# Gated token mixer followed by a product-key expert feed-forward layer

A Trainium2 kernel in raw Bass, and a series of changes to it. Each change is traced through the code, then its result is given.

Weight tiles stream through four slots: SP loads `w_raw`, ACT rounds it to `w_hi`, DVE subtracts to get `w_lo`, and PE multiplies into `bank[b]`, with `raw_loaded`, `hi_done`, `lo_done`, `job_done` and `bank_free` tracking the tiles. After the mixer, DVE's `retrieve` ranks product-key scores for two chunks of tokens at a time while PE and ACT finish the query tiles and run the expert tiles of U through `u_tile` and `gelu_tile`. The gates and key indices are transposed into `e1_t`, `e2_t` and `gate_t`, and six rounds of one-hot products build the gate table in `g_dram` for the 384 dense tokens. The first 128 tokens take their expert rows by gather instead. Buffers of different phases share SBUF addresses through `MemoryMap`, and semaphores alone order the engines.

## The inputs

The reference program's inputs, by name, type and shape:

~~~text
x: float32 [1, 512, 1024]
norm_mix_g: float32 [1, 1024]
w_in: float32 [1, 1024, 6144]
conv_w: float32 [1, 3, 1024]
w_conv_out: float32 [1, 1024, 1024]
pool_w: float32 [1, 4, 256, 256]
pool_scale: float32 [1, 1024]
w_pool_out: float32 [1, 1024, 1024]
w_out: float32 [1, 1024, 1024]
norm_ffn_g: float32 [1, 1024]
w_query: float32 [1, 1024, 2048]
sub_keys: float32 [1, 8, 2, 128, 128]
expert_u: float32 [1, 16384, 1024]
expert_v: float32 [1, 16384, 1024]
norm_final_g: float32 [1024]
~~~

## The kernel

This version passes the check below. Parts that the changes do not touch are left out, as marked.

~~~python
from contextlib import ExitStack
import numpy as np
import concourse.bass as bass
import concourse.mybir as mybir
F32, F32R, U32 = mybir.dt.float32, mybir.dt.float32r, mybir.dt.uint32
ALU, ACT, AX = mybir.AluOpType, mybir.ActivationFunctionType, mybir.AxisListType
P = 128
T = 512
D = 1024
NB = D // P
TAPS = 3
WINDOWS = (2, 4, 8, 16)
PAD = max(WINDOWS)
HEADS = 8
TOPK = 16
KEYS = 128
HALVES = 2 * HEADS
CHUNKS = T // P
UNITS = CHUNKS * HEADS
EPS = 1e-6
SLOTS = 4
LOWEST = -3.4028234663852886e38
N_IN, N_POOL = 4 * NB, len(WINDOWS)
AT_POOL = N_IN
AT_GATE = AT_POOL + N_POOL
AT_OUT = AT_GATE + 4 * NB
AT_QUERY = AT_OUT + NB
AT_U = AT_QUERY + HALVES
AT_V = AT_U + KEYS
N_TILES = AT_V + KEYS
GT = P
DT = T - GT
DENSE = slice(GT, T)
PAIRS = HEADS * TOPK
ROW_SLOTS = 4
TOP_A, LOW_B = 4, 4
WIDE = TOP_A * TOPK
CANDS = WIDE + (TOPK - TOP_A) * LOW_B
TOPK_STEPS = UNITS // 2 - 3
ONEHOT_AT = TOPK_STEPS + 2
ROUND = 2
TOKENS_PER_ROUND = 64
ROUNDS = DT // TOKENS_PER_ROUND
PLAIN_AT = ONEHOT_AT + ROUND * ROUNDS
U_STEPS = KEYS // SLOTS
TOKENS_PER_GROUP = 4
GROUPS_PER_ROUND = TOKENS_PER_ROUND // TOKENS_PER_GROUP
ROWS_ONEHOT = 2 * 8
ROWS_OF_ROUND = (1, 2) * SLOTS
ROWS_PLAIN = ROWS_ONEHOT + ROUNDS * sum(ROWS_OF_ROUND)
PIECE = 32
N_PIECES = DT // PIECE
USES_GATE = NB
USES_OUT = USES_GATE + NB
USES_QUERY = USES_OUT + NB // SLOTS
USES_U = USES_QUERY + HALVES // SLOTS
USES_V = USES_U + U_STEPS
COL_G_MIX, COL_G_FFN, COL_G_FIN, COL_SCALE, COL_CONV = 0, 8, 16, 24, 32
COL_INV = COL_CONV + TAPS * NB
N_PARAMS = COL_INV + PAD
def ds(i, n=1):
    return bass.ds(i, n)
class MemoryMap:
    def __init__(self, nc, at):
        self.nc, self.at = nc, at
    def __call__(self, name, shape, dtype=F32):
        size = 4 * int(np.prod(shape[1:]))
        tensor = self.nc.alloc_sbuf_tensor_at(name, shape, dtype, offset=self.at)
        self.at += (size + 31) // 32 * 32
        return tensor
class Chain:
    def __init__(self, engine, sem):
        self.engine, self.sem, self.count, self.base = engine, sem, 0, 0
    def enter(self, i, per_pass):
        self.start, self.per_pass, self.count = self.base + self.count, per_pass, 0
        self.base = i * per_pass + self.start
    def leave(self, passes):
        assert self.count == self.per_pass, (self.count, self.per_pass)
        self.base, self.count = self.start + passes * self.per_pass, 0
    def did(self, instruction):
        instruction.then_inc(self.sem, 1)
        self.count += 1
    def wait(self):
        self.engine.wait_ge(self.sem, self.base + self.count)
    def hold(self, carrier):
        self.wait()
        self.engine.sem_inc(carrier, 1)
def build(nc, x_t, params_d, w_in_d, pool_d, gate_d, w_out_d, query_d, keys_d, u_d, v_d, u_rows, out_d,
          act_dram, g_dram):
    ctx = ExitStack()
    with ctx:
# ... lines 92 to 103 left out
        iota_key = fixed("iota_key", [P, KEYS])
        iota_rank = fixed("iota_rank", [P, TOPK], U32)
        params = fixed("params", [P, N_PARAMS])
        front = MemoryMap(nc, fixed.at)
        u_hi = front("u_hi", [P, NB, T], F32R)
        u_lo = front("u_lo", [P, NB, T], F32R)
        mix_hi = front("mix_hi", [P, NB, T], F32R)
        mix_lo = front("mix_lo", [P, NB, T], F32R)
        in_loop = MemoryMap(nc, front.at)
        c_sb = in_loop("c_sb", [P, T])
        z_pad = in_loop("z_pad", [P, TAPS - 1 + T])
# ... lines 115 to 120 left out
        mixed_f = in_loop("mixed_f", [P, T])
        gate_loop = MemoryMap(nc, front.at)
        merged_hi = gate_loop("merged_hi", [P, NB, T], F32R)
        merged_lo = gate_loop("merged_lo", [P, NB, T], F32R)
        sig_a = gate_loop("sig_a", [P, T])
        sig_b = gate_loop("sig_b", [P, T])
        peer = MemoryMap(nc, fixed.at)
        keys_t = peer("keys_t", [P, HALVES, KEYS])
        q_sb = peer("q_sb", [P, SLOTS, T])
        scores = peer("scores", [P, CHUNKS, HALVES, KEYS])
        rest = MemoryMap(nc, peer.at)
        act_out = rest("act_out", [P, SLOTS, DT])
        e1_t = rest("e1_t", [P, DT])
        e2_t = rest("e2_t", [P, DT])
        gate_t = rest("gate_t", [P, DT])
        best = rest("best", [P, CHUNKS, HEADS, TOPK])
        e1 = rest("e1", [P, CHUNKS, HEADS, TOPK])
        e2 = rest("e2", [P, CHUNKS, HEADS, TOPK])
        denom = rest("denom", [P, CHUNKS, HEADS])
        expert = rest("expert", [P, 2 * PAIRS + ROW_SLOTS], U32)
        row_index = rest("row_index", [P, ROW_SLOTS], U32)
        rows = rest("rows", [P, ROW_SLOTS, D])
        x_tok = rest("x_tok", [P, D])
        after_topk = MemoryMap(nc, rest.at)
        out_tok = after_topk("out_tok", [P, D])
        dots = after_topk("dots", [P, PAIRS])
        top_v = rest("top_v", [P, 2, 2, TOPK])
        top_i = rest("top_i", [P, 2, 2, TOPK], U32)
        less = rest("less", [P, 4, KEYS])
        cand = rest("cand", [P, 2, CANDS])
        cand_less = rest("cand_less", [P, 2, CANDS])
        keyed = rest("keyed", [P, 4, KEYS])
        top_c = rest("top_c", [P, 2, TOPK])
        pos = rest("pos", [P, 2, TOPK], U32)
        rank = rest("rank", [P, 2, 2, TOPK], U32)
        place = rest("place", [P, 4, 2, TOPK], U32)
        found = rest("found", [P, 2, 2, TOPK, TOPK])
        assert rest.at <= nc.sbuf_usable_end and gate_loop.at <= nc.sbuf_usable_end
        g_build = MemoryMap(nc, fixed.at)
        oh1 = g_build("oh1", [P, SLOTS, TOKENS_PER_GROUP, KEYS])
        oh2 = g_build("oh2", [P, SLOTS, TOKENS_PER_GROUP, KEYS])
        g_sb = g_build("g_sb", [P, 2, KEYS, PIECE])
        assert g_build.at <= peer.at
        v_part = MemoryMap(nc, fixed.at)
        act_in = v_part("act_in", [P, SLOTS, DT])
        g_in = v_part("g_in", [P, N_PIECES, SLOTS, PIECE])
        a_f = v_part("a_f", [P, 2, DT])
        a_hi = v_part("a_hi", [P, SLOTS, DT], F32R)
        a_lo = v_part("a_lo", [P, SLOTS, DT], F32R)
        assert v_part.at <= peer.at
        out_sb = MemoryMap(nc, fixed.at)("out_sb", [P, NB, T])
        bank = [ctx.enter_context(nc.psum_tensor(f"bank{b}", [P, T], F32)) for b in range(8)]
        def sem(name):
            return ctx.enter_context(nc.semaphore(name))
# ... lines 175 to 198 left out
        shifted, exp_ready, gates_ready = sem("shifted"), sem("exp_ready"), sem("gates_ready")
        turned, turned_copied = sem("turned"), sem("turned_copied")
        gaps_ready = sem("gaps_ready")
        oh1_ready = sem("oh1_ready")
# ... lines 203 to 223 left out
        def _(sp):
            def load_raw(source, k, n, slot):
                if not isinstance(n, int) or n >= SLOTS:
                    sp.wait_ge(lo_done, n - SLOTS + 1)
                sp.dma_start(w_raw[:, slot, :], source[ds(k), :, :].rearrange("o p d -> (o p) d")
                             ).then_inc(raw_loaded[slot], 16)
            def load_all(source, first, count, start=0):
                with sp.Fori(start // SLOTS, count // SLOTS) as i:
                    for b in range(SLOTS):
                        load_raw(source, SLOTS * i + b, SLOTS * i + (first + b), b)
# ... lines 234 to 251 left out
            def load_v_group(g):
                for b in range(SLOTS):
                    load_raw(v_d, SLOTS * g + b, SLOTS * g + (AT_V + b), b)
                    if not isinstance(g, int):
                        sp.wait_ge(af_ready, SLOTS * g + (b - SLOTS + 1))
                    sp.wait_ge(act_stored[b], 16 * g + 16)
                    sp.dma_start(act_in[:, b, :], act_dram[ds(SLOTS * g + b), :, :].rearrange("o p t -> (o p) t")
                                 ).then_inc(act_loaded[b], 16)
                    if b == 0:
                        if not isinstance(g, int):
                            sp.wait_ge(af_ready, SLOTS * g)
                        sp.dma_start(g_in[:], g_dram[:, :, ds(SLOTS * g, SLOTS), :]).then_inc(g_loaded, 16)
# ... lines 264 to 271 left out
        def _(pool):
# ... lines 273 to 275 left out
            pool.memset(ident[:], 0.0).then_inc(consts, 1)
            pool.iota(iota_rank[:], pattern=[[1, TOPK]], base=0, channel_multiplier=0).then_inc(consts, 1)
            pool.iota(iota_key[:], pattern=[[1, KEYS]], base=0, channel_multiplier=0,
                      allow_small_or_imprecise_dtypes=True).then_inc(consts, 1)
# ... lines 280 to 282 left out
            def gather(table, r, slot):
                pool.wait_ge(rows_used, r + 1)
                pool.sem_inc(wait_carried, 1)
                pool.indirect_dma_start(out=rows[:, slot, :], out_offset=None,
                                        in_=table.rearrange("a p d -> (a p) d"),
                                        in_offset=bass.IndirectOffsetOnAxis(ap=row_index[:, slot:slot + 1], axis=0)
                                        ).then_inc(rows_loaded[slot], 16)
# ... lines 290 to 294 left out
        def _(act):
            def root(count):
                act.wait_ge(var_ready, count)
                act.activation(scratch[:, 0, :], row_stat[:], ACT.Sqrt).then_inc(root_ready, 1)
            def split_weight(n, slot, times):
                act.wait_ge(raw_loaded[slot], 16 * times)
                if not isinstance(n, int) or n >= SLOTS:
                    act.wait_ge(job_done, n - SLOTS + 1)
                act.activation(w_hi[:, slot, :], w_raw[:, slot, :], ACT.Copy).then_inc(hi_done, 1)
            def norm_hi(base):
                for j in range(NB):
                    act.wait_ge(xn_f, base + j + 1)
                    act.activation(xn_hi[:, j, :], scratch[:, j % 2, :], ACT.Copy).then_inc(xn_h, 1)
# ... lines 308 to 360 left out
                def copy_scores(b):
                    act.wait_ge(scored, SLOTS * i + (b + 1))
                    act.activation(scores[:, :, ds(SLOTS * i + b), :].rearrange("p c o n -> p c (o n)"),
                                   bank[4 + b][:].rearrange("p (c n) -> p c n", c=CHUNKS),
                                   ACT.Copy).then_inc(scores_ready, 1)
# ... lines 366 to 372 left out
            for k in range(2):
                act.wait_ge(x_turned, k + 1)
                act.activation(x_tok[:, k * T:(k + 1) * T], bank[4 + k][:], ACT.Copy).then_inc(x_tok_ready, 1)
            def gelu_tile(step, b):
                act.wait_ge(job_done, SLOTS * step + (AT_U + b + 1))
                if not isinstance(step, int) or step > 0:
                    act.wait_ge(act_stored[b], 16 * step)
                act.activation(act_out[:, b, :], bank[b][:, DENSE], ACT.Gelu).then_inc(act_ready, 1)
                split_weight(SLOTS * step + (AT_U + SLOTS + b), b, step + (AT_U // SLOTS + 2))
                act.wait_ge(act_ready, SLOTS * step + (b + 1))
                at = act_dram[SLOTS * step + b, :, :] if isinstance(step, int) else \
                    act_dram[ds(SLOTS * step + b), :, :].rearrange("o p t -> (o p) t")
                act.dma_start(at, act_out[:, b, :]).then_inc(act_stored[b], 16)
            key_gap = lambda q: scratch[:, q % 2, :].rearrange("p (t n) -> p t n", n=KEYS)
            def one_hots(s, q):
                if q >= GROUPS_PER_ROUND:
                    s, q = s + 1, q - GROUPS_PER_ROUND
                group = GROUPS_PER_ROUND * s + q
                act.wait_ge(onehots_used, group + 1)
                if not isinstance(group, int) or group >= 2:
                    act.wait_ge(oh1_ready, group - 1)
                for t in range(TOKENS_PER_GROUP):
                    last = act.activation(key_gap(q)[:, t, :], iota_key[:], ACT.Abs, scale=-1.0,
                                          bias=e1_t[:, ds(TOKENS_PER_GROUP * group + t)])
                last.then_inc(gaps_ready, 1)
                act.wait_ge(gaps_ready, group + 1)
                act.activation(oh1[:, q % SLOTS, :, :], key_gap(q), ACT.Relu, scale=-1.0,
                               bias=ones[:, 0:1]).then_inc(oh1_ready, 1)
            def copy_g(s, q):
                k, t = q // 8, TOKENS_PER_GROUP * (q % 8)
                if q % 8 == 0 and (not isinstance(s, int) or s > 0):
                    act.wait_ge(g_stored[k], 16 * s)
                act.wait_ge(onehots_used, GROUPS_PER_ROUND * s + (SLOTS + q + 1))
                act.activation(g_sb[:, k, :, t:t + TOKENS_PER_GROUP].rearrange("p e t -> p t e"),
                               bank[4 + q % SLOTS][:].rearrange("p (t e) -> p t e", e=KEYS),
                               ACT.Copy).then_inc(g_copied, 1)
            def store_g(s, k):
                act.wait_ge(g_copied, GROUPS_PER_ROUND * s + (SLOTS + 8 * (k + 1)))
                act.dma_start(g_dram[:, ds(2 * s + k), :, :].rearrange("p o e t -> p (o e) t"),
                              g_sb[:, k, :, :]).then_inc(g_stored[k], 16)
            def g_round(s, last=False):
                for b in range(ROUND * SLOTS):
                    gelu_tile(ROUND * s + (ONEHOT_AT + b // SLOTS), b % SLOTS)
                    for q in (2 * b, 2 * b + 1):
                        if not last or q + 2 < GROUPS_PER_ROUND:
                            one_hots(s, q + 2)
                        copy_g(s, q)
                    if b % SLOTS == SLOTS - 1:
                        store_g(s, b // SLOTS)
            for b in range(SLOTS):
                gelu_tile(0, b)
            with act.Fori(1, TOPK_STEPS + 1) as step:
                for b in range(SLOTS):
                    gelu_tile(step, b)
            act.wait_ge(shifted, 1)
            act.activation(best[:], best[:], ACT.Exp).then_inc(exp_ready, 1)
            for b in range(SLOTS // 2):
                gelu_tile(TOPK_STEPS + 1, b)
            for k, turned_to in enumerate((e1_t, e2_t, gate_t)):
                act.wait_ge(turned, k + 1)
                act.activation(turned_to[:], bank[4 + k][:, 0:DT], ACT.Copy).then_inc(turned_copied, 1)
            act.sem_inc(g_copied, SLOTS)
            act.wait_ge(turned_copied, 1)
            for b in range(SLOTS // 2, SLOTS):
                gelu_tile(TOPK_STEPS + 1, b)
                one_hots(0, b - SLOTS // 2)
            g_round(0)
            with act.Fori(1, ROUNDS - 1) as s:
                g_round(s)
            g_round(ROUNDS - 1, last=True)
            with act.Fori(PLAIN_AT, U_STEPS - 1) as step:
                for b in range(SLOTS):
                    gelu_tile(step, b)
            def split_a(m, b):
                act.wait_ge(af_ready, m + 1)
                act.activation(a_hi[:, b, :], a_f[:, b % 2, :], ACT.Copy).then_inc(ah_ready, 1)
            for b in range(SLOTS):
                gelu_tile(U_STEPS - 1, b)
                split_a(b, b)
            act.wait_ge(rows_used, ROW_SLOTS + PAIRS)
            act.activation(dots[:], dots[:], ACT.Gelu).then_inc(dots_gelu, 1)
            with act.Fori(1, KEYS // SLOTS) as g:
                for b in range(SLOTS):
                    split_weight(SLOTS * g + (AT_V + b), b, g + (AT_V // SLOTS + 1))
# ... lines 457 to 464 left out
        def _(pe):
            def k_block(tensor, slot, k):
                return tensor[:, slot, k * P:(k + 1) * P]
            def tile_product(n, b, uses, act_hi, act_lo, parts=None, base=0, tokens=slice(0, T)):
                pe.wait_ge(lo_done, n + 1)
                pe.wait_ge(bank_free[b], uses)
                for k in range(NB):
                    if parts is not None:
                        pe.wait_ge(parts, base + k + 1)
                    hi, lo = k_block(w_hi, b, k), k_block(w_lo, b, k)
                    out = bank[b][:, tokens]
                    pe.matmul(out, hi, act_hi[:, k, tokens], start=k == 0, stop=False)
                    pe.matmul(out, hi, act_lo[:, k, tokens], start=False, stop=False)
                    last = pe.matmul(out, lo, act_hi[:, k, tokens], start=False, stop=k == NB - 1)
                last.then_inc(job_done, 1)
            pe.wait_ge(consts, 7)
            for j in range(NB):
                pe.wait_ge(squared, j + 1)
                pe.matmul(bank[4][:], ones[:], scratch[:, j % 2, :], start=j == 0, stop=j == NB - 1
                          ).then_inc(summed, 1)
            with pe.Fori(0, NB) as i:
                for b in range(SLOTS):
                    tile_product(SLOTS * i + b, b, i + 1, xn_hi, xn_lo, xn_l if b == 0 else None)
            pe.wait_ge(pl_ready, NB)
            for g in range(N_POOL):
# ... lines 490 to 500 left out
                last.then_inc(job_done, 1)
            with pe.Fori(0, NB) as i:
                for b, (a_h, a_l) in enumerate(((xn_hi, xn_lo), (xn_hi, xn_lo), (u_hi, u_lo), (mix_hi, mix_lo))):
                    if b == 2:
                        pe.wait_ge(ul_ready, NB)
                        pe.wait_ge(ml_ready, NB)
                    tile_product(SLOTS * i + (AT_GATE + b), b, i + (USES_GATE + 1), a_h, a_l)
            with pe.Fori(0, NB // SLOTS) as i:
                for b in range(SLOTS):
                    tile_product(SLOTS * i + (AT_OUT + b), b, i + (USES_OUT + 1), merged_hi, merged_lo,
# ... lines 511 to 513 left out
            pe.wait_ge(keys_loaded, 16)
            with pe.Fori(0, HALVES // SLOTS) as i:
                def score(b):
                    pe.wait_ge(q_ready, SLOTS * i + (b + 1))
                    for c in range(CHUNKS):
                        last = pe.matmul(bank[4 + b][:, c * KEYS:(c + 1) * KEYS], q_sb[:, b, c * P:(c + 1) * P],
                                         keys_t[:, ds(SLOTS * i + b), :].rearrange("p o n -> p (o n)"),
                                         start=True, stop=True)
                    last.then_inc(scored, 1)
                for b in range(SLOTS):
                    tile_product(SLOTS * i + (AT_QUERY + b), b, i + (USES_QUERY + 1), xn_hi, xn_lo,
                                 xn_l if b == 0 else None, NB)
                    if b >= 1:
                        score(b - 1)
                score(SLOTS - 1)
            pe.wait_ge(scores_ready, HALVES)
            pe.wait_ge(ident_ready, 1)
            for k in range(2):
                for j in range(4 * k, 4 * k + 4):
                    at = bank[4 + k][:, (j - 4 * k) * P:(j - 4 * k + 1) * P]
                    pe.matmul(at, xn_hi[:, j, 0:GT], ident_r[:], start=True, stop=False)
                    last = pe.matmul(at, xn_lo[:, j, 0:GT], ident_r[:], start=False, stop=True)
                last.then_inc(x_turned, 1)
            def u_tile(step, b):
                tile_product(SLOTS * step + (AT_U + b), b, step + (USES_U + 1), xn_hi, xn_lo, tokens=DENSE)
            with pe.Fori(0, ONEHOT_AT - 1) as step:
                for b in range(SLOTS):
                    u_tile(step, b)
            for b in range(SLOTS // 2):
                u_tile(ONEHOT_AT - 1, b)
            pe.wait_ge(x_tok_ready, 2)
            pe.wait_ge(gates_ready, 1)
            for k, tensor in enumerate((e1, e2, best)):
                for c in range(1, CHUNKS):
                    last = pe.transpose(bank[4 + k][:, (c - 1) * P:c * P],
                                        tensor[:, c, :, :].rearrange("p h r -> p (h r)"), ident[:])
                last.then_inc(turned, 1)
            for b in range(SLOTS // 2, SLOTS):
                u_tile(ONEHOT_AT - 1, b)
            pe.sem_inc(onehots_used, SLOTS)
            with pe.Fori(0, ROUNDS) as s:
                for b in range(ROUND * SLOTS):
                    u_tile(ROUND * s + (ONEHOT_AT + b // SLOTS), b % SLOTS)
                    for q in (2 * b, 2 * b + 1):
                        pe.wait_ge(oh1_ready, GROUPS_PER_ROUND * s + (q + 1))
                        pe.wait_ge(oh2_ready, GROUPS_PER_ROUND * s + (q + 1))
                        pe.wait_ge(g_copied, GROUPS_PER_ROUND * s + (q + 1))
                        for t in range(TOKENS_PER_GROUP):
                            last = pe.matmul(bank[4 + q % SLOTS][:, t * KEYS:(t + 1) * KEYS],
                                             oh1[:, q % SLOTS, t, :], oh2[:, q % SLOTS, t, :],
                                             start=True, stop=True)
                        last.then_inc(onehots_used, 1)
            with pe.Fori(PLAIN_AT, U_STEPS) as step:
                for b in range(SLOTS):
                    u_tile(step, b)
            def v_tile(g, b, first=False, final=False):
                pe.wait_ge(lo_done, SLOTS * g + (AT_V + b + 1))
                pe.wait_ge(al_ready, SLOTS * g + (b + 1))
                for j in range(NB):
                    if first and j < SLOTS:
                        pe.wait_ge(bank_free[j], USES_V + 1)
                    hi, lo = k_block(w_hi, b, j), k_block(w_lo, b, j)
                    out = bank[j][:, DENSE]
                    pe.matmul(out, hi, a_hi[:, b, :], start=first, stop=False)
                    pe.matmul(out, hi, a_lo[:, b, :], start=False, stop=False)
                    last = pe.matmul(out, lo, a_hi[:, b, :], start=False, stop=final)
                last.then_inc(job_done, 1)
            pe.wait_ge(g_copied, SLOTS + DT // TOKENS_PER_GROUP)
            for b in range(SLOTS):
                v_tile(0, b, first=b == 0)
            with pe.Fori(1, KEYS // SLOTS - 1) as g:
                for b in range(SLOTS):
                    v_tile(g, b)
# ... lines 587 to 596 left out
        def _(dve):
            chain = Chain(dve, dve_step)
            norms = [0]
            def split_weight(n, slot):
                dve.wait_ge(hi_done, n + 1)
                dve.tensor_tensor(w_lo[:, slot, :], w_raw[:, slot, :], w_hi[:, slot, :].bitcast(F32),
                                  ALU.subtract).then_inc(lo_done, 1)
            def inverse_rms(source):
                dve.tensor_scalar(row_stat[:], source, 1.0 / D, EPS, ALU.mult, ALU.add).then_inc(var_ready, 1)
                norms[0] += 1
                dve.wait_ge(root_ready, norms[0])
# ... lines 608 to 618 left out
            def norm_apply(base, gain_col):
                def lo(j):
                    dve.wait_ge(xn_h, base + j + 1)
                    dve.tensor_tensor(xn_lo[:, j, :], scratch[:, j % 2, :], xn_hi[:, j, :].bitcast(F32),
                                      ALU.subtract).then_inc(xn_l, 1)
                for j in range(NB):
                    if j >= 2:
                        dve.wait_ge(xn_l, base + j - 1)
                    dve.scalar_tensor_tensor(scratch[:, j % 2, :], h_t[:, j, :],
                                             params[:, gain_col + j:gain_col + j + 1], row_stat[:],
                                             ALU.mult, ALU.mult).then_inc(xn_f, 1)
                    if j >= 1:
                        lo(j - 1)
# ... lines 632 to 643 left out
            def in_block(i, window):
# ... lines 645 to 681 left out
                chain.wait()
                dve.tensor_tensor(u_f[:], bank[3][:], conv[:, 0, :], ALU.mult).then_inc(uf_ready, 1)
                split_weight(SLOTS * i + 7, 3)
                dve.wait_ge(uh_ready, i + 1)
# ... lines 686 to 700 left out
            with dve.Fori(0, NB) as i:
# ... lines 702 to 706 left out
                for b, sig in ((2, sig_a), (3, sig_b)):
# ... lines 708 to 711 left out
                    dve.sem_inc(bank_free[b], 1)
                dve.tensor_tensor(scratch[:, 0, :], sig_a[:], sig_b[:], ALU.add).then_inc(gf_ready, 1)
                dve.wait_ge(gh_ready, i + 1)
                dve.tensor_tensor(merged_lo[:, ds(i), :], scratch[:, 0, :], merged_hi[:, ds(i), :].bitcast(F32),
                                  ALU.subtract).then_inc(gl_ready, 1)
            chain.leave(NB)
            chain.did(dve.memset(row_stat[:], 0.0))
            with dve.Fori(0, NB // SLOTS) as i:
                chain.enter(i, SLOTS)
                for b in range(SLOTS):
                    block_j = h_t[:, ds(SLOTS * i + b), :].rearrange("p o t -> p (o t)")
                    dve.wait_ge(job_done, SLOTS * i + (AT_OUT + b + 1))
                    dve.tensor_tensor(block_j, bank[b][:], block_j, ALU.add).then_inc(h_ready, 1)
                    split_weight(SLOTS * i + (AT_OUT + SLOTS + b), b)
                    dve.wait_ge(squared, SLOTS * i + (NB + b + 1))
                    dve.sem_inc(bank_free[b], 1)
                    chain.wait()
                    chain.did(dve.tensor_tensor(row_stat[:], row_stat[:], scratch[:, b % 2, :], ALU.add))
            chain.leave(NB // SLOTS)
            chain.wait()
# ... lines 732 to 734 left out
            norm_apply(NB, COL_G_FFN)
            def u_split(step, b):
                dve.wait_ge(act_ready, SLOTS * step + (b + 1))
                dve.sem_inc(bank_free[b], 1)
                split_weight(SLOTS * step + (AT_U + SLOTS + b), b)
            def retrieve(h, c, split):
                halves = [(k, k // 2, k % 2) for k in range(4)]
                row = lambda k: keyed[:, k, :]
                chain.did(dve.tensor_copy(keyed[:].rearrange("p (u h) n -> p u h n", u=2),
                                          scores[:, c:c + 2, ds(2 * h, 2), :]))
                chain.hold(held)
                for k, u, half in halves:
                    chain.did(dve.max(top_v[:, u, half, 0:8], row(k)))
                chain.hold(held)
                for k, u, half in halves:
                    chain.did(dve.max_index(top_i[:, u, half, 0:8], top_v[:, u, half, 0:8], row(k)))
                    chain.did(dve.match_replace(less[:, k, :], top_v[:, u, half, 0:8], row(k), LOWEST))
                split(0)
                chain.hold(held)
                for k, u, half in halves:
                    chain.did(dve.max(top_v[:, u, half, 8:16], less[:, k, :]))
                chain.hold(held)
                for k, u, half in halves:
                    chain.did(dve.max_index(top_i[:, u, half, 8:16], top_v[:, u, half, 8:16], less[:, k, :]))
                shape = [P, 2, TOPK, TOPK]
                for first, count, width, at in ((0, TOP_A, TOPK, 0), (TOP_A, TOPK - TOP_A, LOW_B, WIDE)):
                    part = [P, 2, count, width]
                    chain.did(dve.tensor_tensor(
                        cand[:, :, at:at + count * width].rearrange("p u (a b) -> p u a b", a=count),
                        top_v[:, :, 0, first:first + count].unsqueeze(3).broadcast_to(part),
                        top_v[:, :, 1, 0:width].unsqueeze(2).broadcast_to(part), ALU.add))
                split(1)
                chain.hold(held)
                unit = lambda u: top_c[:, u, :]
                for u in range(2):
                    chain.did(dve.max(unit(u)[:, 0:8], cand[:, u, :]))
                chain.hold(held)
                for u in range(2):
                    chain.did(dve.max_index(pos[:, u, 0:8], unit(u)[:, 0:8], cand[:, u, :]))
                    chain.did(dve.match_replace(cand_less[:, u, :], unit(u)[:, 0:8], cand[:, u, :], LOWEST))
                chain.hold(held)
                for u in range(2):
                    chain.did(dve.max(unit(u)[:, 8:16], cand_less[:, u, :]))
                split(2)
                chain.hold(held)
                for u in range(2):
                    chain.did(dve.max_index(pos[:, u, 8:16], unit(u)[:, 8:16], cand_less[:, u, :]))
                chain.wait()
                chain.did(dve.tensor_copy(best[:, c:c + 2, ds(h), :], top_c[:].unsqueeze(2)))
                wide_a, low_a, low_b, high_b = (place[:, k, :, :] for k in range(4))
                chain.did(dve.tensor_single_scalar(wide_a, pos[:], 4, ALU.logical_shift_right))
                chain.did(dve.tensor_single_scalar(low_a, pos[:], 2, ALU.logical_shift_right))
                chain.did(dve.tensor_single_scalar(low_b, pos[:], LOW_B - 1, ALU.bitwise_and))
                chain.did(dve.tensor_single_scalar(high_b, pos[:], TOPK - LOW_B, ALU.bitwise_and))
                chain.wait()
                chain.did(dve.scalar_tensor_tensor(rank[:, 0, :, :], low_a, float(TOP_A - WIDE // LOW_B), wide_a,
                                                   ALU.add, ALU.max))
                chain.did(dve.scalar_tensor_tensor(high_b, pos[:], float(WIDE), high_b, ALU.is_lt, ALU.mult))
                chain.wait()
                chain.did(dve.scalar_tensor_tensor(rank[:, 1, :, :], low_b, 0.0, high_b, ALU.add, ALU.add))
                chain.wait()
                for half in range(2):
                    chain.did(dve.tensor_tensor(found[:, half], rank[:, half].unsqueeze(3).broadcast_to(shape),
                                                iota_rank[:].unsqueeze(1).unsqueeze(1).broadcast_to(shape),
                                                ALU.is_equal))
                split(3)
                chain.wait()
                for half in range(2):
                    chain.did(dve.tensor_tensor(found[:, half], found[:, half],
                                                top_i[:, :, half, :].unsqueeze(2).broadcast_to(shape), ALU.mult))
                chain.wait()
                for half, to in enumerate((e1, e2)):
                    chain.did(dve.tensor_reduce(to[:, c:c + 2, ds(h), :].rearrange("p c o r -> p c (o r)"),
                                                found[:, half], AX.X, ALU.add))
            def q_split(i, b):
                dve.wait_ge(q_ready, SLOTS * i + b + 1)
                dve.sem_inc(bank_free[b], 1)
                split_weight(AT_QUERY + SLOTS * (i + 1) + b, b)
            for b in range(SLOTS):
                q_split(0, b)
            for i, (h, c) in enumerate(((0, 0), (0, 2), (1, 0)), 1):
                dve.wait_ge(scores_ready, SLOTS)
                retrieve(h, c, lambda b: q_split(i, b))
                chain.wait()
            retrieve(1, 2, lambda b: u_split(0, b))
            chain.wait()
            dve.wait_ge(scores_ready, HALVES)
            with dve.Fori(2, HEADS) as h:
                chain.enter(h - 2, 2 * 47)
                for k in range(2):
                    retrieve(h, 2 * k, lambda b: u_split(2 * h + (k - 3), b))
                    chain.wait()
            chain.leave(HEADS - 2)
            flat = lambda tensor: tensor[:, 0, :, :].rearrange("p h r -> p (h r)")
            for k in range(2):
                chain.did(dve.scalar_tensor_tensor(expert[:, k * PAIRS:(k + 1) * PAIRS], flat(e2), float(KEYS),
                                                   flat(e1), ALU.mult, ALU.add))
            chain.wait()
            chain.did(dve.tensor_copy(expert[:, 2 * PAIRS:], expert[:, 0:ROW_SLOTS]))
            chain.did(dve.tensor_copy(row_index[:], expert[:, 0:ROW_SLOTS]))
            chain.wait()
            dve.sem_inc(rows_used, ROW_SLOTS)
            over_ranks = lambda tensor: tensor[:].unsqueeze(3).broadcast_to([P, CHUNKS, HEADS, TOPK])
            chain.did(dve.tensor_copy(denom[:].unsqueeze(3), best[:, :, :, 0:1]))
            chain.wait()
            dve.tensor_tensor(best[:], best[:], over_ranks(denom), ALU.subtract).then_inc(shifted, 1)
            def use_row(r, slot, times, use):
                dve.wait_ge(rows_loaded[slot], 16 * times)
                dve.tensor_copy(row_index[:, slot:slot + 1], expert[:, ds(r + ROW_SLOTS)])
                use(r, slot).then_inc(rows_used, 1)
            def dot(r, slot):
                return dve.scalar_tensor_tensor(rows[:, slot, :], rows[:, slot, :], 1.0, x_tok[:], ALU.mult, ALU.mult,
                                                accum_out=dots[:, ds(r)])
            def u_dots(s, per_pass, at, first, count):
                for k in range(first, first + count):
                    use_row(per_pass * s + (at + k), k % ROW_SLOTS,
                            per_pass // ROW_SLOTS * s + (at // ROW_SLOTS + k // ROW_SLOTS + 1), dot)
            dve.wait_ge(x_tok_ready, 2)
            for b in range(SLOTS):
                u_split(TOPK_STEPS, b)
                u_dots(0, 8, 0, 2 * b, 2)
            dve.wait_ge(exp_ready, 1)
            chain.did(dve.tensor_reduce(denom[:], best[:], AX.X, ALU.add))
            chain.wait()
            chain.did(dve.reciprocal(denom[:], denom[:]))
            chain.wait()
            dve.tensor_tensor(best[:], best[:], over_ranks(denom), ALU.mult).then_inc(gates_ready, 1)
            for b in range(SLOTS):
                u_split(TOPK_STEPS + 1, b)
                u_dots(0, 8, 8, 2 * b, 2)
            dve.wait_ge(turned_copied, 3)
            with dve.Fori(0, ROUNDS) as s:
                for b in range(ROUND * SLOTS):
                    for q in (2 * b, 2 * b + 1):
                        dve.wait_ge(onehots_used, GROUPS_PER_ROUND * s + (q + 1))
                        for t in range(TOKENS_PER_GROUP):
                            token = ds(TOKENS_PER_ROUND * s + (TOKENS_PER_GROUP * q + t))
                            last = dve.tensor_scalar(oh2[:, q % SLOTS, t, :], iota_key[:], e2_t[:, token],
                                                     gate_t[:, token], ALU.is_equal, ALU.mult)
                        last.then_inc(oh2_ready, 1)
                    u_split(ROUND * s + (ONEHOT_AT + b // SLOTS), b % SLOTS)
# ... lines 876 to 880 left out
            def mask(m, g, b):
                dve.wait_ge(act_loaded[b], 16 * g + 16)
                if b == 0:
                    dve.wait_ge(g_loaded, 16 * g + 16)
                if b < 2:
                    if not isinstance(g, int):
                        dve.wait_ge(al_ready, m - 1)
                else:
                    dve.wait_ge(al_ready, m - 1)
                dve.tensor_tensor(a_f[:, b % 2, :].rearrange("p (c t) -> p c t", t=PIECE),
                                  act_in[:, b, :].rearrange("p (c t) -> p c t", t=PIECE),
                                  g_in[:, :, b, :], ALU.mult).then_inc(af_ready, 1)
            def mask_lo(m, b):
                dve.wait_ge(ah_ready, m + 1)
                dve.tensor_tensor(a_lo[:, b, :], a_f[:, b % 2, :], a_hi[:, b, :].bitcast(F32), ALU.subtract
                                  ).then_inc(al_ready, 1)
# ... lines 897 to 901 left out
            def accumulate(r, slot):
                return dve.scalar_tensor_tensor(out_tok[:], rows[:, slot, :], dots[:, ds(r - PAIRS)], out_tok[:],
                                                ALU.mult, ALU.add)
            def v_row(g, b):
                dve.wait_ge(rows_used, ROW_SLOTS * g + (PAIRS + b))
                use_row(ROW_SLOTS * (g - 1) + (PAIRS + b), b, g + PAIRS // ROW_SLOTS, accumulate)
# ... lines 908 to 921 left out
            for j in range(NB):
                dve.wait_ge(acc_done, j + 1)
                dve.tensor_tensor(h_t[:, j, :], bank[j][:], h_t[:, j, :], ALU.add).then_inc(h2_ready, 1)
            dve.wait_ge(summed, 2 * NB + 1)
            inverse_rms(bank[0][:])
            for j in range(NB):
                dve.scalar_tensor_tensor(out_sb[:, j, :], h_t[:, j, :],
                                         params[:, COL_G_FIN + j:COL_G_FIN + j + 1], row_stat[:],
                                         ALU.mult, ALU.mult).then_inc(out_ready, 1)
def tiles(w):
    return w.reshape(NB, P, -1, P).transpose(2, 1, 0, 3).reshape(-1, P, D)
def per_channel(v):
    return v.reshape(NB, P).T
def kernel(x, norm_mix_g, w_in, conv_w, w_conv_out, pool_w, pool_scale, w_pool_out, w_out, norm_ffn_g,
# ... lines 936 to 961 left out
    aps = [nc.dram_tensor(k, v.shape, F32, kind="ExternalInput").ap() for k, v in arrays.items()]
    out = nc.dram_tensor("out", (P, NB, T), F32, kind="ExternalOutput").ap()
    act_dram = nc.dram_tensor("act_dram", (KEYS, P, DT), F32, kind="Internal").ap()
    g_dram = nc.dram_tensor("g_dram", (P, N_PIECES, KEYS, PIECE), F32, kind="Internal").ap()
# ... lines 966 to 969 left out
~~~

## The check

Each version is built for the chip and then run in the instruction-level simulator with its race detector on. The run must end, and the outputs must be finite and agree with the reference within bounds. A version can fail by a data race (a PSUM bank conflict among them), a semaphore race, a deadlock, NaN or inf, wrong values, a read of memory that it has not written, or a refusal by the build. The simulator fills memory that was never written with NaN and refuses most reads of bytes that still belong to an earlier tile.

## Change 1, to the kernel above

~~~diff
--- before.py
+++ after.py
@@ -33,9 +33,6 @@
 DENSE = slice(GT, T)
 PAIRS = HEADS * TOPK
 ROW_SLOTS = 4
-TOP_A, LOW_B = 4, 4
-WIDE = TOP_A * TOPK
-CANDS = WIDE + (TOPK - TOP_A) * LOW_B
 TOPK_STEPS = UNITS // 2 - 3
 ONEHOT_AT = TOPK_STEPS + 2
 ROUND = 2
@@ -147,13 +144,12 @@
         top_v = rest("top_v", [P, 2, 2, TOPK])
         top_i = rest("top_i", [P, 2, 2, TOPK], U32)
         less = rest("less", [P, 4, KEYS])
-        cand = rest("cand", [P, 2, CANDS])
-        cand_less = rest("cand_less", [P, 2, CANDS])
+        cand = rest("cand", [P, 2, TOPK * TOPK])
+        cand_less = rest("cand_less", [P, 2, TOPK * TOPK])
         keyed = rest("keyed", [P, 4, KEYS])
         top_c = rest("top_c", [P, 2, TOPK])
         pos = rest("pos", [P, 2, TOPK], U32)
         rank = rest("rank", [P, 2, 2, TOPK], U32)
-        place = rest("place", [P, 4, 2, TOPK], U32)
         found = rest("found", [P, 2, 2, TOPK, TOPK])
         assert rest.at <= nc.sbuf_usable_end and gate_loop.at <= nc.sbuf_usable_end
         g_build = MemoryMap(nc, fixed.at)
@@ -426,16 +422,15 @@
                     gelu_tile(step, b)
             act.wait_ge(shifted, 1)
             act.activation(best[:], best[:], ACT.Exp).then_inc(exp_ready, 1)
-            for b in range(SLOTS // 2):
+            for b in range(SLOTS):
                 gelu_tile(TOPK_STEPS + 1, b)
             for k, turned_to in enumerate((e1_t, e2_t, gate_t)):
                 act.wait_ge(turned, k + 1)
                 act.activation(turned_to[:], bank[4 + k][:, 0:DT], ACT.Copy).then_inc(turned_copied, 1)
+            act.wait_ge(turned_copied, 1)
             act.sem_inc(g_copied, SLOTS)
-            act.wait_ge(turned_copied, 1)
-            for b in range(SLOTS // 2, SLOTS):
-                gelu_tile(TOPK_STEPS + 1, b)
-                one_hots(0, b - SLOTS // 2)
+            for q in range(2):
+                one_hots(0, q)
             g_round(0)
             with act.Fori(1, ROUNDS - 1) as s:
                 g_round(s)
@@ -536,11 +531,9 @@
                 last.then_inc(x_turned, 1)
             def u_tile(step, b):
                 tile_product(SLOTS * step + (AT_U + b), b, step + (USES_U + 1), xn_hi, xn_lo, tokens=DENSE)
-            with pe.Fori(0, ONEHOT_AT - 1) as step:
+            with pe.Fori(0, ONEHOT_AT) as step:
                 for b in range(SLOTS):
                     u_tile(step, b)
-            for b in range(SLOTS // 2):
-                u_tile(ONEHOT_AT - 1, b)
             pe.wait_ge(x_tok_ready, 2)
             pe.wait_ge(gates_ready, 1)
             for k, tensor in enumerate((e1, e2, best)):
@@ -548,8 +541,6 @@
                     last = pe.transpose(bank[4 + k][:, (c - 1) * P:c * P],
                                         tensor[:, c, :, :].rearrange("p h r -> p (h r)"), ident[:])
                 last.then_inc(turned, 1)
-            for b in range(SLOTS // 2, SLOTS):
-                u_tile(ONEHOT_AT - 1, b)
             pe.sem_inc(onehots_used, SLOTS)
             with pe.Fori(0, ROUNDS) as s:
                 for b in range(ROUND * SLOTS):
@@ -757,12 +748,9 @@
                 for k, u, half in halves:
                     chain.did(dve.max_index(top_i[:, u, half, 8:16], top_v[:, u, half, 8:16], less[:, k, :]))
                 shape = [P, 2, TOPK, TOPK]
-                for first, count, width, at in ((0, TOP_A, TOPK, 0), (TOP_A, TOPK - TOP_A, LOW_B, WIDE)):
-                    part = [P, 2, count, width]
-                    chain.did(dve.tensor_tensor(
-                        cand[:, :, at:at + count * width].rearrange("p u (a b) -> p u a b", a=count),
-                        top_v[:, :, 0, first:first + count].unsqueeze(3).broadcast_to(part),
-                        top_v[:, :, 1, 0:width].unsqueeze(2).broadcast_to(part), ALU.add))
+                chain.did(dve.tensor_tensor(cand[:].rearrange("p u (a b) -> p u a b", a=TOPK),
+                                            top_v[:, :, 0, :].unsqueeze(3).broadcast_to(shape),
+                                            top_v[:, :, 1, :].unsqueeze(2).broadcast_to(shape), ALU.add))
                 split(1)
                 chain.hold(held)
                 unit = lambda u: top_c[:, u, :]
@@ -781,17 +769,8 @@
                     chain.did(dve.max_index(pos[:, u, 8:16], unit(u)[:, 8:16], cand_less[:, u, :]))
                 chain.wait()
                 chain.did(dve.tensor_copy(best[:, c:c + 2, ds(h), :], top_c[:].unsqueeze(2)))
-                wide_a, low_a, low_b, high_b = (place[:, k, :, :] for k in range(4))
-                chain.did(dve.tensor_single_scalar(wide_a, pos[:], 4, ALU.logical_shift_right))
-                chain.did(dve.tensor_single_scalar(low_a, pos[:], 2, ALU.logical_shift_right))
-                chain.did(dve.tensor_single_scalar(low_b, pos[:], LOW_B - 1, ALU.bitwise_and))
-                chain.did(dve.tensor_single_scalar(high_b, pos[:], TOPK - LOW_B, ALU.bitwise_and))
-                chain.wait()
-                chain.did(dve.scalar_tensor_tensor(rank[:, 0, :, :], low_a, float(TOP_A - WIDE // LOW_B), wide_a,
-                                                   ALU.add, ALU.max))
-                chain.did(dve.scalar_tensor_tensor(high_b, pos[:], float(WIDE), high_b, ALU.is_lt, ALU.mult))
-                chain.wait()
-                chain.did(dve.scalar_tensor_tensor(rank[:, 1, :, :], low_b, 0.0, high_b, ALU.add, ALU.add))
+                chain.did(dve.tensor_single_scalar(rank[:, 0, :, :], pos[:], 4, ALU.logical_shift_right))
+                chain.did(dve.tensor_single_scalar(rank[:, 1, :, :], pos[:], TOPK - 1, ALU.bitwise_and))
                 chain.wait()
                 for half in range(2):
                     chain.did(dve.tensor_tensor(found[:, half], rank[:, half].unsqueeze(3).broadcast_to(shape),
@@ -820,7 +799,7 @@
             chain.wait()
             dve.wait_ge(scores_ready, HALVES)
             with dve.Fori(2, HEADS) as h:
-                chain.enter(h - 2, 2 * 47)
+                chain.enter(h - 2, 2 * 41)
                 for k in range(2):
                     retrieve(h, 2 * k, lambda b: u_split(2 * h + (k - 3), b))
                     chain.wait()
~~~

The change ranks all TOPK * TOPK candidate sums instead of the pruned set, decodes `pos` with one shift and one mask, and runs all four tiles of the last top-k step before the transposes. Two things are to be checked: whether `retrieve` issues exactly 41 counted instructions per call, and whether ACT and PE meet `job_done`, `turned` and `g_copied` in compatible orders.

`retrieve` counts one copy into `keyed`, 4 `max`, 8 `max_index` and `match_replace`, 4 `max` and 4 `max_index`, which is 21. One add now fills all 256 elements per unit of `cand`, making 22. Ranking takes 2, 4, 2 and 2, so 32. The copy to `best`, one shift and one mask give 35, and three pairs ending in the reductions give 41, as `chain.enter(h - 2, 2 * 41)` states. `pos` is 16a + b, which the shift by 4 and the mask 15 separate.

PE runs steps 0 to 14 whole, so `job_done` reaches 152 before it waits for `gates_ready`. Step 14 needs only `u_split(13, b)`, which DVE issues ahead of `gates_ready`, and ACT raises `exp_ready` before its four `gelu_tile(14, b)`. The transposes then lift `turned` to 3. ScalarE's queue is strict FIFO (the Trainium skill, "PSUM — Partial Sum Buffer"), so `act.wait_ge(turned_copied, 1)` covers `e1_t`. PE overwrites those banks only after `oh2_ready`, which DVE raises behind `turned_copied` 3, so `g_copied` opens nothing early.

Verdict: it passes the check.

Result: the version passed the check.

## Change 2, on top of change 1

~~~diff
--- before.py
+++ after.py
@@ -33,6 +33,9 @@
 DENSE = slice(GT, T)
 PAIRS = HEADS * TOPK
 ROW_SLOTS = 4
+TOP_A, LOW_B = 4, 4
+WIDE = TOP_A * TOPK
+CANDS = WIDE + (TOPK - TOP_A) * LOW_B
 TOPK_STEPS = UNITS // 2 - 3
 ONEHOT_AT = TOPK_STEPS + 2
 ROUND = 2
@@ -150,6 +153,7 @@
         top_c = rest("top_c", [P, 2, TOPK])
         pos = rest("pos", [P, 2, TOPK], U32)
         rank = rest("rank", [P, 2, 2, TOPK], U32)
+        place = rest("place", [P, 4, 2, TOPK], U32)
         found = rest("found", [P, 2, 2, TOPK, TOPK])
         assert rest.at <= nc.sbuf_usable_end and gate_loop.at <= nc.sbuf_usable_end
         g_build = MemoryMap(nc, fixed.at)
@@ -427,10 +431,11 @@
             for k, turned_to in enumerate((e1_t, e2_t, gate_t)):
                 act.wait_ge(turned, k + 1)
                 act.activation(turned_to[:], bank[4 + k][:, 0:DT], ACT.Copy).then_inc(turned_copied, 1)
+            act.sem_inc(g_copied, SLOTS)
             act.wait_ge(turned_copied, 1)
-            act.sem_inc(g_copied, SLOTS)
-            for q in range(2):
-                one_hots(0, q)
+            for b in range(SLOTS // 2, SLOTS):
+                gelu_tile(TOPK_STEPS + 1, b)
+                one_hots(0, b - SLOTS // 2)
             g_round(0)
             with act.Fori(1, ROUNDS - 1) as s:
                 g_round(s)
@@ -541,6 +546,8 @@
                     last = pe.transpose(bank[4 + k][:, (c - 1) * P:c * P],
                                         tensor[:, c, :, :].rearrange("p h r -> p (h r)"), ident[:])
                 last.then_inc(turned, 1)
+            for b in range(SLOTS // 2, SLOTS):
+                u_tile(ONEHOT_AT - 1, b)
             pe.sem_inc(onehots_used, SLOTS)
             with pe.Fori(0, ROUNDS) as s:
                 for b in range(ROUND * SLOTS):
~~~

The change restores the pruning constants and the `place` buffer, and adds `u_tile` and `gelu_tile` calls for slots 2 and 3 after the transposes and their copies. Two things are to be checked: whether `job_done` rises exactly once per weight tile, and whether `hi_done`, `act_ready` and `act_stored` rise exactly once per tile that their waiters count.

`with pe.Fori(0, ONEHOT_AT) as step` already runs `u_tile(14, b)` for all four slots, tiles 148 to 151, and leaves `job_done` at 152. The added PE loop runs tiles 150 and 151 again and lifts it to 154. The repeat of tile 150 waits for `lo_done` 151 and `bank_free[2]` 37, both true since the first pass. ACT's first `gelu_tile(14, 2)`, let through by `job_done` 151, calls `split_weight(154, 2, 39)` and rewrites `w_hi[:, 2, :]`. PE's wait on `gates_ready` reaches back only to the Exp behind `exp_ready`, ahead of that split. PE's read of `w_hi` slot 2 is therefore unordered against the write: a data race.

ACT keeps its four-slot loop and repeats slots 2 and 3, so `act_ready` reaches 62 for 60 tiles and `hi_done` 158 for 156. The second write of `act_out[:, 2, :]` waits for `act_stored[2]` 224, while the first store ends at 240. This second fault comes later: it queues behind the `gate_t` copy, whereas the repeated matmul follows the transposes directly with its waits met.

Verdict: it fails with a data race.

Result: the version failed with a data race.

~~~text
RaceCondition: Single-core race (core 0)
READ(w_hi_51) without proper synchronization with prior op WRITE(w_hi_51) which is Activation instruction #413, but this READ is only synchronized with Activation instructions through #405.
Prior Instruction I-1070 : ACT Activation wait:S[job_done]>=151 out=[dt.float32r@w_hi_51_set+2048:[[4096, 128], [1, 1024]]] in=[dt.float32@w_raw_50_set+2048:[[4096, 128], [1, 1024]], 0, 1, 0] func=ActivationFunctionType.Copy  update:S[hi_done]++1
Current Instruction I-3325 :  PE Matmult wait:S[bank_free2]>=37 out=[dt.float32@bank2_set+128:[[512, 128], [1, 384]]] in=[dt.float32r@xn_hi_53_set+128:[[4096, 128], [1, 384]], dt.float32r@w_hi_51_set+2048:[[4096, 128], [1, 128]]] start_tensor_calc=True stop_tensor_calc=False tile_size=(128, 128) tile_position=(0, 0) 
~~~

## Change 3, to the kernel above

~~~diff
--- before.py
+++ after.py
@@ -426,7 +426,7 @@
                     gelu_tile(step, b)
             act.wait_ge(shifted, 1)
             act.activation(best[:], best[:], ACT.Exp).then_inc(exp_ready, 1)
-            for b in range(SLOTS // 2):
+            for b in range(SLOTS):
                 gelu_tile(TOPK_STEPS + 1, b)
             for k, turned_to in enumerate((e1_t, e2_t, gate_t)):
                 act.wait_ge(turned, k + 1)
~~~

The change makes the ACT loop before the `turned` copies call `gelu_tile` for all four slots instead of the first two, with the later loop unchanged. Two things are to be checked: whether `hi_done` and `act_ready` rise once per tile that DVE counts, and whether each read of `bank[b]` by `gelu_tile` precedes the write that `bank_free[b]` permits.

ACT's first loop now takes step 14 through slot 3, leaving `act_ready` at 60 and `hi_done` at 156. PE can serve it: `u_tile(14, 2)` and `u_tile(14, 3)` follow transposes whose waits on `x_tok_ready` and `gates_ready` need nothing of ACT beyond its Exp. The unchanged later loop then repeats both slots, so `act_ready` ends at 62 and `hi_done` at 158. DVE's `u_split(15, 0)` waits for 61, which a repeat supplies, so the counts run two ahead.

The repeated Gelu reads `bank[2]` again after DVE may have raised `bank_free[2]` to 38. `u_tile(15, 2)` still cannot overwrite it, because PE first passes `oh1_ready` 1 and 2, which `one_hots` raises behind the repeats. The bank reads hold.

What breaks is `act_out`. The first `gelu_tile(14, 2)` starts a store from `act_out[:, 2, :]` that takes `act_stored[2]` from 224 to 240. The repeat waits for `16 * step`, again 224, and writes the same slot while that store may be reading it: a data race. This Gelu precedes the repeated `split_weight`, so it is met before any harm from the doubled counts.

Verdict: it fails with a data race.

Result: the version failed with a data race.

~~~text
RaceCondition: Single-core race (core 0)
WRITE(act_out_83) without proper synchronization with prior op READ(act_out_83) that updates act_stored2 to 240, but this WRITE only waited on act_stored2 >= 224. The prior op is SDMA packets on HWDGE queue of Activation (qActDynamicHW) engines 0,1,2,3,4,5,6,7,8,9,10,11,12,13,14,15 (#58 on engine 0).
Prior Instruction I-1072 : ACT DMACopy wait:S[act_ready]>=59 out=[dt.float32@act_dram_set+2850816:[[384, 128], [1, 384]]] in=[dt.float32@act_out_83_set+768:[[1536, 128], [1, 384]]] queue=qActDynamicHW mode=Copy oob_is_err=True cce_op=AluOpType.bypass single_packet=False ant_dge_precooked=True  update:S[act_stored2]+=16
[cut]
~~~
